# A change to a kernel

A Trainium2 kernel in Tile for eight cores. Each change is traced through the code before it is run; then its result is given, and at the end why.

## The inputs

From the reference program:

~~~python
D_MODEL = 2048
BATCH = 1
SEQ = 256
DEPTH = 1
HEAD_DIM = 128
N_HEAD_SLOTS = 8
DILATED_GROUPS = ((128, 1), (512, 4), (2048, 16))
N_GROUPS = len(DILATED_GROUPS)
ATTN_WIDTH = N_HEAD_SLOTS * HEAD_DIM
POOL_WINDOWS = (2, 4, 8, 16)
N_POOL_GROUPS = len(POOL_WINDOWS)
POOL_WIDTH = D_MODEL // 2
POOL_GROUP = POOL_WIDTH // N_POOL_GROUPS
N_BRANCHES = 2
SPLIT_SIZES = (N_GROUPS * ATTN_WIDTH,
               N_GROUPS * ATTN_WIDTH,
               N_GROUPS * ATTN_WIDTH,
               ATTN_WIDTH,
               POOL_WIDTH,
               POOL_WIDTH,
               N_BRANCHES * D_MODEL)
IN_WIDTH = sum(SPLIT_SIZES)
DEEPNORM_ALPHA = (2.0 * DEPTH) ** 0.25
DEEPNORM_BETA = (8.0 * DEPTH) ** -0.25
LN_EPS = 1e-5
NEG_INF = -1e30
kernel_name = "hybrid_dilated_attn_pool_gated_deepnorm"
_drawn_inputs = setup_float32
def setup_float32(seed: int = 0) -> dict:
    key = jax.random.key(0)
    ks = jax.random.split(key, 11)
    f32 = jnp.float32
    x = jax.random.normal(ks[0], (BATCH, SEQ, D_MODEL), f32)
    w_in = jax.random.normal(ks[1], (DEPTH, D_MODEL, IN_WIDTH), f32) * D_MODEL ** -0.5
    b_gate = jax.random.normal(ks[2], (DEPTH, N_BRANCHES * D_MODEL), f32) * 0.02
    w_pool = jax.random.normal(ks[3], (DEPTH, N_POOL_GROUPS, POOL_GROUP, POOL_GROUP), f32) * POOL_GROUP ** -0.5
    pool_scale = 1.0 + 0.02 * jax.random.normal(ks[4], (DEPTH, POOL_WIDTH), f32)
    w_proj_attn = jax.random.normal(ks[5], (DEPTH, ATTN_WIDTH, D_MODEL), f32) * ATTN_WIDTH ** -0.5 * DEEPNORM_BETA
    w_proj_pool = jax.random.normal(ks[6], (DEPTH, POOL_WIDTH, D_MODEL), f32) * POOL_WIDTH ** -0.5 * DEEPNORM_BETA
    w_out = jax.random.normal(ks[7], (DEPTH, D_MODEL, D_MODEL), f32) * D_MODEL ** -0.5 * DEEPNORM_BETA
    ln_gamma = 1.0 + 0.02 * jax.random.normal(ks[8], (DEPTH, D_MODEL), f32)
    ln_beta = 0.02 * jax.random.normal(ks[9], (DEPTH, D_MODEL), f32)
    return {"x": x, "w_in": w_in, "b_gate": b_gate, "w_pool": w_pool, "pool_scale": pool_scale,
            "w_proj_attn": w_proj_attn, "w_proj_pool": w_proj_pool, "w_out": w_out,
            "ln_gamma": ln_gamma, "ln_beta": ln_beta}
def setup_float32(seed=0):
    import zlib
    import numpy as np
    out = dict(_drawn_inputs(seed))
    spreads = {}
    factors = {'b_gate': 8.0,
     'pool_scale': 8.0,
     'w_proj_attn': 3.109,
     'ln_gamma': 2.862,
     'ln_beta': 2.783}
    for name, (base, spread) in spreads.items():
        noise = np.random.default_rng([zlib.crc32(name.encode()), seed]).standard_normal(out[name].shape)
        drawn = base * np.exp(spread * noise) if base else spread * noise
        out[name] = __import__('jax').numpy.asarray(drawn.astype(out[name].dtype))
    for name, factor in factors.items():
        out[name] = (out[name] * factor).astype(out[name].dtype)
    return out
def setup_inputs():
    return {k: jnp.asarray(v).astype(jnp.bfloat16) for k, v in setup_float32(0).items()}
~~~

## The kernel

This version passes the check below.

~~~python
import concourse.bass as bass
import concourse.tile as tile
from concourse import mybir
from concourse.libnrt import (
    TRN2_NUM_CORES_PER_NODE as NODE,
    PhysicalAddress,
    get_dma_mask_from_physical,
    logical_to_physical_core_id,
)
F32 = mybir.dt.float32
BF16 = mybir.dt.bfloat16
I32 = mybir.dt.int32
ACTF = mybir.ActivationFunctionType
ALU = mybir.AluOpType
AX = mybir.AxisListType
ET = mybir.EngineType
ALPHA = 2.0 ** 0.25
EPS = 1e-5
SCALE = 128.0 ** -0.5
ALLC = ("core_a", "core_b", "hbm")
def input_shard_spec():
    return {
        "w_pool": (None, ("core_a", "core_b"), None, "hbm"),
        "pool_scale": (None, ALLC),
        "w_proj_attn": (None, None, ALLC),
        "w_proj_pool": (None, None, ALLC),
        "w_out": (None, None, ALLC),
        "ln_gamma": (None, ALLC),
        "ln_beta": (None, ALLC),
    }
def kernel(tc, ins, outs):
    nc = tc.nc
    x, w_in, out = ins["x"], ins["w_in"], outs[0]
    wcol = w_in[0].rearrange("(k p) (n c) -> p k n c", p=128, c=256)
    with (
        tc.sbuf_pool(name="sb", bufs=1) as sb,
        tc.sbuf_pool(name="wp", bufs=4) as wp,
        tc.psum_pool(name="ps", bufs=1) as ps,
        tc.manual_schedule(engines={ET.PE, ET.SP, ET.Activation, ET.Pool, ET.DVE}),
    ):
        def S(shape, dt, name):
            return sb.tile(shape, dt, name=name)
        def P(shape, dt, tag, name):
            return ps.tile(shape, dt, name=name, tag=tag)
        mm = nc.tensor.matmul
        x_sb = [S([128, 2, 256], BF16, f"x{i}") for i in range(2)]
        xT = [S([128, 2, 256], BF16, f"xT{i}") for i in range(2)]
        xq = S([128, 128], BF16, "xq")
        xTq = S([128, 128], BF16, "xTq")
        every_q = S([128, 8, 128], BF16, "every_q")
        xo = S([128, 256], BF16, "xo")
        xTo = S([128, 256], BF16, "xTo")
        xTh = S([128, 256], BF16, "xTh")
        every_x = S([128, 8, 2, 128], BF16, "every_x")
        xTp = S([128, 8, 2, 128], BF16, "xTp")
        xres = S([128, 2, 256], BF16, "xres")
        wpool = S([128, 2, 128], BF16, "wpool")
        gam = S([128, 256], BF16, "gam")
        bet = S([128, 256], BF16, "bet")
        prm = S([128, 5], BF16, "prm")
        cmf = S([128, 2, 4, 256], BF16, "cmf")
        va = S([128, 2, 2, 128], BF16, "va")
        vb = S([128, 2, 128], BF16, "vb")
        uo = S([128, 2, 128], BF16, "uo")
        pks = S([128, 2, 256], BF16, "pks")
        every_ya = S([128, 8, 256], BF16, "every_ya")
        every_yp = S([128, 8, 256], BF16, "every_yp")
        every_m = [[S([128, 8, 128], BF16, f"every_m{j}{t}") for t in range(2)] for j in range(2)]
        every_st = [S([128, 8, 6], F32, f"every_st{t}") for t in range(2)]
        every_o = [[S([128, 2, 256], BF16, f"every_o{t}{d}") for d in range(4)] for t in range(2)]
        shared = [every_q, every_x, cmf, va, vb, uo, pks, every_ya, every_yp, *every_m[0], *every_m[1], *every_st, *every_o[0], *every_o[1]]
        ident = S([128, 128], BF16, "ident")
        ones = S([128, 512], BF16, "ones")
        nc.gpsimd.memset(ones[:], 1.0)
        nc.gpsimd.affine_select(ident[:], ones[:, 0:128], [[-1, 128]], ALU.is_equal, 0.0, base=0, channel_multiplier=1)
        def ld_x(eng, i):
            eng.dma_start(out=x_sb[i][:], in_=x[0, :, i * 256:(i + 1) * 256].rearrange("(t p) c -> p t c", p=128))
        def arms(engines):
            for arm in tc.SwitchCoreId(engines, n=4 * NODE):
                phys = [logical_to_physical_core_id(lg, arm.node_id_4 & 1, trn_type="TRN2") for lg in range(NODE)]
                lg = phys.index(arm.pa.phys)
                yield arm, phys, lg, lg % 8
        wdma = nc.sync.dma_start
        w0 = [wp.tile([128, 4, 2, 256] if i == 2 else [128, 2, 4, 256], BF16, name=("cm0", "cm1", "tm0", "cm2")[i], tag="w") for i in range(4)]
        ld_x(nc.sync, 0)
        for arm, phys, lg, rank in arms([ET.SP]):
            p_, h_ = divmod(rank, 2)
            c0, cz = h_ * 12 + p_, h_ * 8 + 36 + p_
            def static_cm(i, w):
                for kk in range(2):
                    wdma(out=w[:, kk, 0:3, :], in_=wcol[:, 2 * i + kk, c0:c0 + 9:4, :])
                wdma(out=w[:, :, 3, :], in_=wcol[:, 2 * i:2 * i + 2, cz, :])
            w = w0[0]
            wdma(out=w[:, 0, 0:3, :], in_=wcol[:, 0, c0:c0 + 9:4, :])
            wdma(out=w[:, :, 3, :], in_=wcol[:, 0:2, cz, :])
            ld_x(nc.sync, 1)
            wdma(out=xq[:], in_=x[0, h_ * 128:h_ * 128 + 128, 512 + p_ * 128:640 + p_ * 128])
            wdma(out=w[:, 1, 0:3, :], in_=wcol[:, 1, c0:c0 + 9:4, :])
            static_cm(1, w0[1])
            wdma(out=xo[:], in_=x[0, h_ * 128:h_ * 128 + 128, 1024 + p_ * 256:1280 + p_ * 256])
            for kk in (0, 2):
                for b, n in enumerate((h_ * 4 + 28 + p_, h_ * 16 + 24 + p_)):
                    wdma(out=w0[2][:, kk:kk + 2, b, :], in_=wcol[:, kk:kk + 2, n, :])
            static_cm(2, w0[3])
        pid = nc.sync.partition_id()
        pair = pid // 2
        hb = pid % 2
        wt = dict(zip((("cm", 0), ("cm", 1), ("tm", 0), ("cm", 2)), w0))
        def ld_cm(i):
            w = wt["cm", i] = wp.tile([128, 2, 4, 256], BF16, name=f"cm{i}", tag="w")
            for kk in range(2):
                wdma(out=w[:, kk, 0:3, :], in_=wcol[:, 2 * i + kk, bass.ds(hb * 12 + pair, 3, step=4), :])
                if kk == 0:
                    wdma(out=w[:, :, 3, :], in_=wcol[:, 2 * i:2 * i + 2, bass.ds(hb * 8 + 36 + pair, 1), :].rearrange("p k n c -> p k (n c)"))
        def ld_tm(i):
            w = wt["tm", i] = wp.tile([128, 4, 2, 256], BF16, name=f"tm{i}", tag="w")
            wdma(out=w[:, :, 0, :], in_=wcol[:, 4 * i:4 * i + 4, bass.ds(hb * 4 + 28 + pair, 1), :].rearrange("p k n c -> p k (n c)"))
            wdma(out=w[:, :, 1, :], in_=wcol[:, 4 * i:4 * i + 4, bass.ds(hb * 16 + 24 + pair, 1), :].rearrange("p k n c -> p k (n c)"))
        def ld_g(i):
            w = wt["g", i] = wp.tile([128, 4, 2, 256], BF16, name=f"g{i}", tag="w")
            return [
                wdma(out=w[:, :, b, :], in_=wcol[:, 4 * i:4 * i + 4, bass.ds(pid + 48 + 8 * b, 1), :].rearrange("p k n c -> p k (n c)"))
                for b in range(2)]
        def ld_p(i):
            w = wt["p", i] = S([128, 8, 256], BF16, "p1") if i == 1 else wp.tile([128, 8, 256], BF16, name=f"p{i}", tag="w")
            src = (ins["w_proj_attn"][0], ins["w_proj_pool"][0], ins["w_out"][0, 0:1024], ins["w_out"][0, 1024:2048])[i]
            v = src.rearrange("(r p) d -> p r d", p=128)
            n = 4 if i < 2 else 2
            return [wdma(out=w[:, h:h + n, :], in_=v[:, h:h + n, :]) for h in range(0, 8, n)]
        def ld_small(i):
            if i == 0:
                for a in range(2):
                    wdma(out=wpool[:, a], in_=ins["w_pool"][0, 0, a * 128:(a + 1) * 128])
                for b in range(2):
                    wdma(out=prm[:, 2 * b:2 * b + 2],
                         in_=ins["b_gate"][0, b * 2048:(b + 1) * 2048].rearrange("(h j c) -> c h j", h=8, c=128)[:, bass.ds(pid, 1), :].rearrange("c h j -> c (h j)"))
                wdma(out=prm[:, 4:5], in_=ins["pool_scale"][0].rearrange("(c a) -> c a", a=1))
            elif i == 1:
                wdma(out=xres[:], in_=x[0].rearrange("(t p) (h c) -> p t h c", p=128, h=8)[:, :, bass.ds(pid, 1), :].rearrange("p t h c -> p t (h c)"))
            else:
                return [wdma(out=gam[:], in_=ins["ln_gamma"][0].partition_broadcast(128)),
                        wdma(out=bet[:], in_=ins["ln_beta"][0].partition_broadcast(128))]
        loads = [(ld_cm, i) for i in range(3, 8)] + [(ld_tm, i) for i in range(1, 4)] + [
            (ld_g, 0), (ld_g, 1), (ld_small, 0), (ld_g, 2), (ld_g, 3), (ld_p, 0), (ld_p, 1), (ld_p, 2), (ld_small, 1), (ld_p, 3)]
        def after(dmas, insts):
            for d in dmas:
                for i in insts:
                    tc.add_manual_dep(d.ins, i.ins.name, mybir.DependencyInfo(mybir.DependencyClass.Sync, mybir.DependencyReason.DATA),
                                      reason="keep the DMA queues free for an exchange")
        def load_next():
            nxt = loads.pop(0)
            dmas = nxt[0](*nxt[1:])
            if loads and loads[0][0] is ld_small:
                load_next()
            return dmas
        vpid = nc.vector.partition_id()
        Di = [S([128, 256], I32, f"Di{b}") for b in range(2)]
        for b in range(2):
            nc.gpsimd.iota(Di[b][:], [[-1, 256]], base=b, channel_multiplier=2)
        Ei = S([128, 128], I32, "Ei")
        nc.gpsimd.iota(Ei[:], [[-1, 128]], base=0, channel_multiplier=1)
        obi = S([128, 256], I32, "obi")
        nc.gpsimd.iota(obi[:], [[1, 256]], base=1, channel_multiplier=0)
        Bi = [S([128, 256], I32, f"Bi{b}") for b in range(2)]
        for b in range(2):
            nc.gpsimd.iota(Bi[b][:], [[1, 256]], base=-128 * b, channel_multiplier=-1)
        epst = S([128, 1], F32, "epst")
        nc.gpsimd.memset(epst[:], 4 * EPS)
        w4 = S([128, 4], F32, "w4")
        for g, w in enumerate((2, 4, 8, 16)):
            nc.gpsimd.memset(w4[:, g:g + 1], float(w))
        Df = S([128, 256], F32, "Df")
        mask = S([128, 2, 512], F32, "mask")
        ge = S([128, 256], F32, "ge")
        tmpi = S([128, 128], I32, "tmpi")
        tmpf = S([128, 256], F32, "tmpf")
        wv = S([128, 1], F32, "wv")
        rc = S([128, 256], F32, "rc")
        band = [S([128, 256], BF16, f"band{b}") for b in range(2)]
        Bf = S([128, 256], F32, "Bf")
        b1 = S([128, 256], F32, "b1")
        def const_a(b):
            nc.vector.tensor_copy(Df[:], Di[b][:])
            nc.vector.tensor_scalar(tmpf[:], Df[:], 128.0, None, ALU.is_le)
            nc.vector.scalar_tensor_tensor(mask[:, b, 0:256], Df[:], 0.0, tmpf[:], ALU.is_ge, ALU.mult)
        def const_b():
            nc.vector.tensor_copy(Df[:, 0:128], Ei[:])
            nc.vector.tensor_scalar(ge[:, 0:128], Df[:, 0:128], 0.0, None, ALU.is_ge)
            for g in (1, 2):
                nc.vector.tensor_scalar(tmpi[:], Ei[:], (0, 1, 7)[g], None, ALU.bitwise_and)
                nc.vector.tensor_copy(tmpf[:, 0:128], tmpi[:])
                nc.vector.scalar_tensor_tensor(mask[:, 0, 128 + g * 128:256 + g * 128], tmpf[:, 0:128], 0.0, ge[:, 0:128], ALU.is_equal, ALU.mult)
        def const_c():
            nc.vector.tensor_copy(mask[:, 1, 256:512], mask[:, 0, 256:512])
            nc.vector.tensor_scalar(mask[:], mask[:], 1e30, -1e30, ALU.mult, ALU.add)
            nc.vector.tensor_copy(wv[:], w4[:, bass.ds(vpid // 2, 1)])
            nc.vector.tensor_copy(rc[:], obi[:])
            nc.vector.tensor_scalar(rc[:], rc[:], wv[:], None, ALU.min)
            nc.vector.reciprocal(rc[:], rc[:])
        def const_d(b):
            nc.vector.tensor_copy(Bf[:], Bi[b][:])
            nc.vector.tensor_scalar(b1[:], Bf[:], wv[:], None, ALU.is_lt)
            nc.vector.scalar_tensor_tensor(b1[:], Bf[:], 0.0, b1[:], ALU.is_ge, ALU.mult)
            nc.vector.tensor_tensor(b1[:], b1[:], rc[:], ALU.mult)
            nc.vector.scalar_tensor_tensor(band[b][:], Bf[:], 0.0, b1[:], ALU.is_equal, ALU.subtract)
        consts = [lambda: const_a(0), lambda: const_a(1), const_b, const_c, lambda: const_d(0), lambda: const_d(1)]
        with tc.collective(replica_groups=[list(range(8))], shared_outs=[t[:] for t in shared], sems=10) as cc:
            done = cc.sems[9]
            sent, sources = [], []
            def bcast(dst, src, k):
                inc = cc.remote_dma_broadcast_einops(dst, src, remote_sem=cc.sems[k], repeat="R p f -> S p R f", local_sem=done)
                sent.append(nc.gpsimd.remote_dma_broadcast_local_sem_inc)
                sources.append(src)
                cc.wait_inc(cc.sems[k], inc, acquire=[dst])
            def pair_exchange(k, plan, acquire):
                for arm in tc.SwitchCoreId([ET.Pool], n=4 * NODE):
                    phys = [logical_to_physical_core_id(lg, arm.node_id_4 & 1, trn_type="TRN2") for lg in range(NODE)]
                    lg = phys.index(arm.pa.phys)
                    moves = plan(lg % 2)
                    trs, used = [], 0
                    for to_mate, n, src, dst in moves:
                        pd = phys[lg ^ 1] if to_mate else phys[lg]
                        engines = ((1 << n) - 1) << used
                        used += n
                        assert get_dma_mask_from_physical(arm.pa.phys, pd) & engines == engines
                        pa = PhysicalAddress.from_phys(pd)
                        trs.append(bass.RemoteDMATransfer(
                            dma_engine_mask=engines, srcs=[src],
                            dsts=[bass.Dst(dst, rid=pa.rid, pnc=pa.pnc, write_sem=cc.sems[k].sem)],
                            alu_op=bass.HOSTGEN_ALU_COPY))
                    cc.remote_dma_fused(trs, local_sem=done)
                sent.append(16)
                sources.extend(src for _, _, src, _ in moves)
                cc.wait_inc(cc.sems[k], 16, acquire=acquire)
            px1 = P([128, 256], BF16, "b3", "px1k")
            pcm = [P([128, 2, 256], F32, f"b{s}", f"pcm{s}") for s in range(4)]
            po2 = [P([128, 256], F32, f"b{6 + t}", f"pout{t}") for t in range(2)]
            def xpose(i):
                px = P([128, 2, 256], BF16, "b5", f"px{i}")
                for kk in range(2):
                    for t in range(2):
                        nc.tensor.transpose(px[:, kk, t * 128:(t + 1) * 128], x_sb[i][:, t, kk * 128:(kk + 1) * 128], ident[:])
                nc.vector.tensor_copy(xT[i][:], px[:])
            px0 = [P([128, 128], BF16, f"b{4 + t}", f"px0{t}") for t in range(2)]
            def xpose0(kk, t, dst):
                nc.tensor.transpose(dst, x_sb[0][:, t, kk * 128:(kk + 1) * 128], ident[:])
            def xTk(k):
                if k < 4:
                    return xT[k // 2][:, k % 2, :]
                if k < 8:
                    return every_q[:, 2 * (k - 4):2 * (k - 4) + 2, :].rearrange("p a b -> p (a b)")
                p, kk = divmod(k - 8, 2)
                return every_x[:, 2 * p:2 * p + 2, kk, :]
            def xTt(k, t):
                return every_x[:, k // 2 * 2 - 8 + t, k % 2, :] if k >= 8 else xTk(k)[:, t * 128:(t + 1) * 128]
            def xTpar(k, par):
                if k < 4:
                    return xT[k // 2][:, k % 2, par::2]
                if k < 8:
                    return xTk(k)[:, par::2]
                return xTp[:, k - 8, par, :]
            def qshare():
                pxq = P([128, 128], BF16, "b4", "pxq")
                nc.tensor.transpose(pxq[:], xq[:], ident[:])
                nc.scalar.copy(xTq[:], pxq[:])
                bcast(every_q[:], xTq[:], 0)
            def xshare():
                pxo = P([128, 256], BF16, "b4", "pxo")
                for kk in range(2):
                    nc.tensor.transpose(pxo[:, kk * 128:(kk + 1) * 128], xo[:, kk * 128:(kk + 1) * 128], ident[:])
                nc.vector.tensor_copy(xTh[:], pxo[:])
            def xsend(mm_op):
                after([nc.vector.tensor_copy(xTo[:], xTh[:])], [mm_op])
                bcast(every_x[:].rearrange("p r k t -> p r (k t)"), xTo[:], 1)
            def run_consts(n):
                for _ in range(min(n, len(consts))):
                    consts.pop(0)()
            def warm(t, stop):
                mm(po2[t][:], ones[:, 0:128], ones[:, 0:256], start=True, stop=stop)
            for i in range(8):
                warm(i % 2, i < 6)
            nc.scalar.preload_act_table(ACTF.Exp)
            for t in range(2):
                xpose0(0, t, px0[t][:])
                (nc.scalar.copy if t else nc.vector.tensor_copy)(xT[0][:, 0, t * 128:(t + 1) * 128], px0[t][:])
            for t in range(2):
                xpose0(1, t, px1[:, t * 128:(t + 1) * 128])
            nc.vector.tensor_copy(xT[0][:, 1, :], px1[:])
            ptm = [P([128, 2, 2, 128], F32, f"b{4 + t}", f"ptm{t}") for t in range(2)]
            def tm_mm(i, ks=range(4)):
                for kk in ks:
                    k = 4 * i + kk
                    for t in range(2):
                        for b, xt in enumerate((xTpar(k, t), xTt(k, t))):
                            op = mm(ptm[t][:, b].rearrange("p a b -> p (a b)"), xt, wt["tm", i][:, kk, b],
                                    start=(k == 0 and b == 0), stop=(k == 15 and b == 1))
                return op
            for i in range(8):
                for kk in range(2):
                    if i == 0 and kk == 1:
                        qshare()
                        xpose(1)
                    if i == 1 and kk == 1:
                        xshare()
                    if i == 0 and kk == 0:
                        for t in range(2):
                            for s in range(4):
                                for h in range(2):
                                    mm(pcm[s][:, h, t * 128:(t + 1) * 128], w0[0][:, 0, s, h * 128:(h + 1) * 128], xT[0][:, 0, t * 128:(t + 1) * 128],
                                       start=(t == 0 and h == 0), stop=False)
                        continue
                    for s in range(4):
                        for h in range(2):
                            mm(pcm[s][:, h, :], wt["cm", i][:, kk, s, h * 128:(h + 1) * 128], xTk(2 * i + kk),
                               start=False, stop=(i == 7 and kk == 1 and h == 1))
                run_consts(1)
                if i >= 4:
                    for k in (2 * i, 2 * i + 1):
                        nc.scalar.copy(xTp[:, k - 8].rearrange("p b (h i) -> p b h i", h=2), xTk(k).rearrange("p h (i b) -> p b h i", b=2))
                if i < 7:
                    load_next()
                if i == 1:
                    xsend(tm_mm(0))
                    load_next()
            cms = S([128, 2, 4, 256], BF16, "cms")
            def by_parity(ap):
                return ap.rearrange("p a (i b) -> p a b i", b=2)
            after(load_next(), [(nc.vector.tensor_copy if s % 2 == 0 else nc.scalar.copy)(
                cms[:, :, s, :].rearrange("p a (b i) -> p a b i", b=2) if s in (1, 2) else cms[:, :, s, :],
                by_parity(pcm[s][:]) if s in (1, 2) else pcm[s][:]) for s in range(4)])
            pair_exchange(2, lambda h: [
                (True, 8, cms[:, 1 - h].rearrange("p a b -> p (a b)"), cmf[:, h].rearrange("p a b -> p (a b)")),
                (False, 8, cms[:, h].rearrange("p a b -> p (a b)"), cmf[:, h].rearrange("p a b -> p (a b)")),
            ], [cmf[:]])
            tm_mm(1)
            load_next()
            tm_mm(2, range(0, 2))
            sc = [P([128, 512], F32, f"b{2 + par}", f"sc{par}") for par in range(2)]
            for par in range(2):
                mm(sc[par][:, 0:256], cmf[:, 0, 0, par::2], cmf[:, 1, 0, :], start=True, stop=False)
                for g in (1, 2):
                    own = slice(par * 128, par * 128 + 128)
                    mm(sc[par][:, 128 + g * 128:256 + g * 128], cmf[:, 0, g, own], cmf[:, 1, g, own], start=False, stop=(g == 2))
            tm_mm(2, range(2, 4))
            load_next()
            tm_mm(3)
            sm = [S([128, 512], F32, f"sm{par}") for par in range(2)]
            mx = S([128, 2], F32, "mx")
            e = [S([128, 512], BF16, f"e{par}") for par in range(2)]
            den = S([128, 2], F32, "den")
            rden = S([128, 2], F32, "rden")
            def softmax(par):
                nc.vector.scalar_tensor_tensor(sm[par][:], sc[par][:], SCALE, mask[:, par, :], ALU.mult, ALU.add)
                nc.vector.tensor_reduce(mx[:, par:par + 1], sm[par][:], AX.X, ALU.max, negate=True)
                nc.scalar.activation(e[par][:], sm[par][:], ACTF.Exp, bias=mx[:, par:par + 1], accum_out=den[:, par:par + 1])
            def normalize(par):
                nc.vector.reciprocal(rden[:, par:par + 1], den[:, par:par + 1])
                nc.vector.tensor_scalar(e[par][:], e[par][:], rden[:, par:par + 1], None, ALU.mult)
            softmax(0)
            softmax(1)
            normalize(0)
            tms = [S([128, 2, 2, 128], BF16, f"tms{i}") for i in range(2)]
            tms_copies = [(nc.vector.tensor_copy if t == 0 else nc.scalar.copy)(tms[i][:, :, t, :], ptm[t][:, i]) for i in range(2) for t in range(2)]
            after(load_next()[1:], tms_copies[2:])
            def flat(ap):
                return ap.rearrange("p a b -> p (a b)")
            def plan_tm(h):
                moves = []
                for m in (True, False):
                    for i, dst in enumerate((va[:, 1], uo[:]) if h else (va[:, 0], vb[:])):
                        moves.append((m, 4, flat(tms[i][:, 1 - h if m else h]), flat(dst)))
                return moves
            pair_exchange(3, plan_tm, [va[:], vb[:], uo[:]])
            normalize(1)
            tz = S([128, 2, 256], F32, "tz")
            nc.scalar.activation(tz[:], cmf[:, :, 3, :], ACTF.Tanh, scale=0.5)
            sz = S([128, 2, 256], F32, "sz")
            nc.vector.scalar_tensor_tensor(sz[:], tz[:], 1.0, cmf[:, :, 3, :], ALU.add, ALU.mult)
            pg = [P([128, 2, 256], F32, f"b{j}", f"pg{j}") for j in range(2)]
            last_load = []
            def gate_mm(ks):
                for k in ks:
                    if k in (4, 10, 12):
                        last_load[:] = load_next()
                    for j in range(2):
                        for b in range(2):
                            mm(pg[j][:, b, :], wt["g", k // 4][:, k % 4, b, j * 128:(j + 1) * 128], xTk(k),
                               start=(k == 0 and b == 0), stop=(k == 15 and b == 1))
            gate_mm(range(0, 4))
            pt = [P([128, 3, 128], BF16, f"b{2 + par}", f"pt{par}") for par in range(2)]
            pt1 = P([128, 2, 64], F32, "b5", "pt1")
            at = S([128, 2, 3, 128], BF16, "at")
            at1 = S([128, 2, 64], BF16, "at1")
            for par in range(2):
                for g in range(3):
                    own = slice(0, 128) if g == 0 else slice(128 + g * 128, 256 + g * 128)
                    nc.tensor.transpose(pt[par][:, g, :], e[par][:, own], ident[:])
                (nc.scalar.copy if par else nc.vector.tensor_copy)(at[:, par], pt[par][:])
            for par in range(2):
                mm(pt1[:, par, :], e[par][:, 128:256], ident[:, 64:128], start=(par == 0), stop=(par == 1))
            nc.vector.tensor_copy(at1[:], pt1[:])
            hprm = S([128, 5], F32, "hprm")
            nc.vector.tensor_scalar(hprm[:], prm[:], 0.5, None, ALU.mult)
            gate_mm(range(4, 6))
            pp = P([128, 256], F32, "b4", "pp")
            mm(pp[:, 0:128], uo[:, 0, :], band[0][:, 0:128], start=True, stop=False)
            mm(pp[:, 128:256], uo[:, 1, :], band[1][:, 128:256], start=False, stop=False)
            mm(pp[:, 128:144], uo[:, 0, :], band[0][:, 128:144], start=False, stop=True)
            pk = S([128, 256], BF16, "pk")
            pk_op = nc.scalar.mul(pk[:], pp[:], -1.0)
            pair_exchange(8, lambda h: [(m, 8, pk[:], pks[:, h]) for m in (True, False)], [pks[:]])
            after(load_next(), [pk_op])
            po = P([128, 256], F32, "b5", "po")
            pov = po[:].rearrange("p (b i) -> p b i", b=2)
            mm(pov, vb[:, 0, :], at[:, :, 0, :], start=True, stop=False)
            mm(pov[:, :, 64:128], vb[:, 1, :], at1[:], start=False, stop=False)
            for g in (1, 2):
                for par in range(2):
                    mm(po[:, par * 128:par * 128 + 128], va[:, g - 1, par, :], at[:, par, g, :],
                       start=False, stop=(g == 2 and par == 1))
            ya = S([128, 256], BF16, "ya")
            def in_order(ap):
                return ap.rearrange("p (i b) -> p b i", b=2)
            nc.vector.scalar_tensor_tensor(in_order(ya[:]), pov, 0.5, in_order(sz[:, 0, :]), ALU.mult, ALU.mult)
            bcast(every_ya[:], ya[:], 4)
            gate_mm(range(6, 10))
            py = P([128, 256], F32, "b2", "py")
            for a in range(2):
                mm(py[:], wpool[:, a, :], pks[:, a, :], start=(a == 0), stop=(a == 1))
            yp = S([128, 256], BF16, "yp")
            yp_op = nc.vector.scalar_tensor_tensor(yp[:], py[:], hprm[:, 4:5], sz[:, 1, :], ALU.mult, ALU.mult)
            bcast(every_yp[:], yp[:], 5)
            gate_mm(range(10, 12))
            after(last_load, [yp_op])
            gate_mm(range(12, 16))
            assert not loads
            tg = [S([128, 2, 256], F32, f"tg{j}") for j in range(2)]
            for j in range(2):
                for b in range(2):
                    nc.scalar.activation(tg[j][:, b, :], pg[j][:, b, :], ACTF.Tanh, bias=hprm[:, 2 * b + j:2 * b + j + 1], scale=0.5)
            nc.scalar.preload_act_table(ACTF.Abs_reciprocal_sqrt)
            pa = [[P([128, 128], F32, (("b5", "b4"), ("b0", "b5"))[t][j], f"pa{j}{t}") for t in range(2)] for j in range(2)]
            pb = [[P([128, 128], F32, (("b3", "b2"), ("b1", "b3"))[t][j], f"pb{j}{t}") for t in range(2)] for j in range(2)]
            ma = [[S([128, 128], F32, f"ma{j}{t}") for t in range(2)] for j in range(2)]
            mb = [[S([128, 128], F32, f"mb{j}{t}") for t in range(2)] for j in range(2)]
            mg = [[S([128, 128], BF16, f"mg{j}{t}") for t in range(2)] for j in range(2)]
            for t in range(2):
                nc.scalar.mul(po2[t][:], xres[:, t, :], 2 * ALPHA)
            for t in range(2):
                tk = slice(t * 128, (t + 1) * 128)
                for j in range(2):
                    for r in range(8):
                        mm(pa[j][t][:], wt["p", 0][:, r, j * 128:(j + 1) * 128], every_ya[:, r, tk], start=(r == 0), stop=(r == 7))
                    nc.vector.scalar_tensor_tensor(ma[j][t][:], tg[j][:, 0, tk], 1.0, pa[j][t][:], ALU.add, ALU.mult)
                    for r in range(8):
                        mm(pb[j][t][:], wt["p", 1][:, r, j * 128:(j + 1) * 128], every_yp[:, r, tk], start=(r == 0), stop=(r == 7))
                    nc.vector.scalar_tensor_tensor(mb[j][t][:], tg[j][:, 1, tk], 1.0, pb[j][t][:], ALU.add, ALU.mult)
                    mg_op = nc.vector.tensor_tensor(mg[j][t][:], mb[j][t][:], ma[j][t][:], ALU.add)
                    if t == j == 0:
                        after(last_load[2:], [mg_op])
                    bcast(every_m[j][t][:], mg[j][t][:], (0, 1, 6, 7)[2 * t + j])
            after(ld_small(2), [mg_op])
            y = [S([128, 256], F32, f"y{t}") for t in range(2)]
            st6 = [S([128, 6], F32, f"st6{t}") for t in range(2)]
            mv = [S([128, 2], F32, f"mv{t}") for t in range(2)]
            rs = [S([128, 1], F32, f"rs{t}") for t in range(2)]
            yb = [S([128, 256], BF16, f"yb{t}") for t in range(2)]
            for t in range(2):
                for j in range(2):
                    for r in range(8):
                        row = 2 * r + j
                        mm(po2[t][:], every_m[j][t][:, r, :], wt["p", 2 + row // 8][:, row % 8, :],
                           start=False, stop=(j == 1 and r == 7))
            seen = [S([128, 1], F32, f"seen{t}") for t in range(2)]
            def stats(t):
                nc.vector.bn_stats(st6[t][:], po2[t][:])
                bcast(every_st[t][:], st6[t][:], 4 + 4 * t)
            def see_stats(t):
                nc.vector.tensor_copy(seen[t][:], st6[t][:, 0:1])
            def aggr(t):
                nc.vector.bn_aggr(mv[t][:], every_st[t][:].rearrange("p a b -> p (a b)"))
                nc.scalar.activation(rs[t][:], mv[t][:, 1:2], ACTF.Abs_reciprocal_sqrt, bias=epst[:])
            def center(t):
                nc.vector.scalar_tensor_tensor(y[t][:], po2[t][:], mv[t][:, 0:1], gam[:], ALU.subtract, ALU.mult)
            def see_rs(t):
                nc.vector.tensor_copy(seen[t][:], rs[t][:])
            def finish(t, cols=slice(0, 256)):
                dst = every_o[t][0][:, 0, cols] if rank == 0 else yb[t][:, cols]
                nc.vector.scalar_tensor_tensor(dst, y[t][:, cols], rs[t][:], bet[:, cols], ALU.mult, ALU.add)
            pieces = ((slice(0, 112), slice(112, 256)), (slice(0, 64), slice(64, 256)))
            for arm, phys, lg, rank in arms([ET.Pool, ET.DVE, ET.Activation]):
                pd = phys[lg - rank]
                d, r = divmod(rank, 2)
                pa_ = PhysicalAddress.from_phys(pd)
                def send(t, cols=slice(0, 256)):
                    if rank == 0:
                        return
                    cc.remote_dma_fused([bass.RemoteDMATransfer(
                        dma_engine_mask=get_dma_mask_from_physical(arm.pa.phys, pd), srcs=[yb[t][:, cols]],
                        dsts=[bass.Dst(every_o[t][d][:, r, cols], rid=pa_.rid, pnc=pa_.pnc, write_sem=cc.sems[4 * t + d].sem)],
                        alu_op=bass.HOSTGEN_ALU_COPY)], local_sem=done)
                    mine.append(bin(get_dma_mask_from_physical(arm.pa.phys, pd)).count("1"))
                    mine_from.append(yb[t][:, cols])
                n_sent, n_sources, mine, mine_from = len(sent), len(sources), [], []
                stats(0)
                see_stats(0)
                aggr(0)
                center(0)
                see_rs(0)
                finish(0, pieces[0][0])
                send(0, pieces[0][0])
                stats(1)
                finish(0, pieces[0][1])
                send(0, pieces[0][1])
                see_stats(1)
                aggr(1)
                center(1)
                see_rs(1)
                for cols in pieces[1]:
                    finish(1, cols)
                    send(1, cols)
                cc.wait_inc(done, sum(sent) + sum(mine), acquire_for_writing=sources + mine_from, block_collective=True)
                del sent[n_sent:], sources[n_sources:]
                if rank == 0:
                    for t in range(2):
                        for dd in range(4):
                            total = sum(bin(get_dma_mask_from_physical(phys[lg + 2 * dd + i], pd)).count("1") for i in range(2) if dd or i)
                            cc.wait_inc(cc.sems[4 * t + dd], 2 * total, acquire=[every_o[t][dd][:]])
            for arm in tc.SwitchCoreId([ET.SP, ET.Pool], n=4 * NODE):
                phys = [logical_to_physical_core_id(lg, arm.node_id_4 & 1, trn_type="TRN2") for lg in range(NODE)]
                if phys.index(arm.pa.phys) % 8 == 0:
                    for t in range(2):
                        for d in (0, 2, 1, 3):
                            (nc.gpsimd if d == 1 else nc.sync).dma_start(
                                out=out[0, t * 128:(t + 1) * 128, d * 512:(d + 1) * 512],
                                in_=every_o[t][d][:].rearrange("p a b -> p (a b)"))
~~~

## The check

Each version is built for the chip and then run in the instruction-level simulator with its race detector on. The run must end, and the outputs must be finite and agree with the reference within bounds. A version can fail by a data race, a semaphore race, a deadlock, NaN or inf, wrong values, a read of memory that it has not written, or a refusal by the build. The simulator fills memory that was never written with NaN and refuses most reads of bytes that still belong to an earlier tile. Tile gives a tile its slot at its first write; tiles of one tag take their slots in the order in which the code first writes them, while other ready work may be reordered; a deadlock over slots is found when the kernel is built.

## Change 1, to the kernel above

~~~diff
--- before.py
+++ after.py
@@ -25,8 +25,6 @@
         "w_proj_attn": (None, None, ALLC),
         "w_proj_pool": (None, None, ALLC),
         "w_out": (None, None, ALLC),
-        "ln_gamma": (None, ALLC),
-        "ln_beta": (None, ALLC),
     }
 def kernel(tc, ins, outs):
     nc = tc.nc
@@ -57,6 +55,8 @@
         wpool = S([128, 2, 128], BF16, "wpool")
         gam = S([128, 256], BF16, "gam")
         bet = S([128, 256], BF16, "bet")
+        gam3 = S([128, 512], BF16, "gam3")
+        bet3 = S([128, 512], BF16, "bet3")
         prm = S([128, 5], BF16, "prm")
         cmf = S([128, 2, 4, 256], BF16, "cmf")
         va = S([128, 2, 2, 128], BF16, "va")
@@ -68,7 +68,8 @@
         every_m = [[S([128, 8, 128], BF16, f"every_m{j}{t}") for t in range(2)] for j in range(2)]
         every_st = [S([128, 8, 6], F32, f"every_st{t}") for t in range(2)]
         every_o = [[S([128, 2, 256], BF16, f"every_o{t}{d}") for d in range(4)] for t in range(2)]
-        shared = [every_q, every_x, cmf, va, vb, uo, pks, every_ya, every_yp, *every_m[0], *every_m[1], *every_st, *every_o[0], *every_o[1]]
+        every_z = S([128, 2, 256], BF16, "every_z")
+        shared = [every_z, every_q, every_x, cmf, va, vb, uo, pks, every_ya, every_yp, *every_m[0], *every_m[1], *every_st, *every_o[0], *every_o[1]]
         ident = S([128, 128], BF16, "ident")
         ones = S([128, 512], BF16, "ones")
         nc.gpsimd.memset(ones[:], 1.0)
@@ -138,8 +139,11 @@
             elif i == 1:
                 wdma(out=xres[:], in_=x[0].rearrange("(t p) (h c) -> p t h c", p=128, h=8)[:, :, bass.ds(pid, 1), :].rearrange("p t h c -> p t (h c)"))
             else:
-                return [wdma(out=gam[:], in_=ins["ln_gamma"][0].partition_broadcast(128)),
-                        wdma(out=bet[:], in_=ins["ln_beta"][0].partition_broadcast(128))]
+                dmas = []
+                for own, far, src in ((gam, gam3, ins["ln_gamma"]), (bet, bet3, ins["ln_beta"])):
+                    dmas.append(wdma(out=own[:], in_=src[0].rearrange("(h c) -> h c", h=8)[bass.ds(pid, 1), :].rearrange("h c -> (h c)").partition_broadcast(128)))
+                    dmas.append(wdma(out=far[:], in_=src[0, 1536:2048].partition_broadcast(128)))
+                return dmas
         loads = [(ld_cm, i) for i in range(3, 8)] + [(ld_tm, i) for i in range(1, 4)] + [
             (ld_g, 0), (ld_g, 1), (ld_small, 0), (ld_g, 2), (ld_g, 3), (ld_p, 0), (ld_p, 1), (ld_p, 2), (ld_small, 1), (ld_p, 3)]
         def after(dmas, insts):
@@ -471,6 +475,9 @@
                         row = 2 * r + j
                         mm(po2[t][:], every_m[j][t][:, r, :], wt["p", 2 + row // 8][:, row % 8, :],
                            start=False, stop=(j == 1 and r == 7))
+            mvl = S([128, 2, 2], F32, "mvl")
+            nb = S([128, 2], F32, "nb")
+            u3 = S([128, 2, 256], BF16, "u3")
             seen = [S([128, 1], F32, f"seen{t}") for t in range(2)]
             def stats(t):
                 nc.vector.bn_stats(st6[t][:], po2[t][:])
@@ -492,15 +499,17 @@
                 pd = phys[lg - rank]
                 d, r = divmod(rank, 2)
                 pa_ = PhysicalAddress.from_phys(pd)
+                def push(src, dst, k):
+                    mask = get_dma_mask_from_physical(arm.pa.phys, pd)
+                    cc.remote_dma_fused([bass.RemoteDMATransfer(
+                        dma_engine_mask=mask, srcs=[src],
+                        dsts=[bass.Dst(dst, rid=pa_.rid, pnc=pa_.pnc, write_sem=cc.sems[k].sem)],
+                        alu_op=bass.HOSTGEN_ALU_COPY)], local_sem=done)
+                    mine.append(bin(mask).count("1"))
+                    mine_from.append(src)
                 def send(t, cols=slice(0, 256)):
-                    if rank == 0:
-                        return
-                    cc.remote_dma_fused([bass.RemoteDMATransfer(
-                        dma_engine_mask=get_dma_mask_from_physical(arm.pa.phys, pd), srcs=[yb[t][:, cols]],
-                        dsts=[bass.Dst(every_o[t][d][:, r, cols], rid=pa_.rid, pnc=pa_.pnc, write_sem=cc.sems[4 * t + d].sem)],
-                        alu_op=bass.HOSTGEN_ALU_COPY)], local_sem=done)
-                    mine.append(bin(get_dma_mask_from_physical(arm.pa.phys, pd)).count("1"))
-                    mine_from.append(yb[t][:, cols])
+                    if rank:
+                        push(yb[t][:, cols], every_o[t][d][:, r, cols], 4 * t + d)
                 n_sent, n_sources, mine, mine_from = len(sent), len(sources), [], []
                 stats(0)
                 see_stats(0)
@@ -510,27 +519,47 @@
                 finish(0, pieces[0][0])
                 send(0, pieces[0][0])
                 stats(1)
+                if d == 3:
+                    nc.vector.bn_aggr(mvl[:, 0, :], st6[1][:])
+                    nc.vector.tensor_scalar(yb[1][:], po2[1][:], mvl[:, 0, 0:1], None, ALU.subtract)
+                    push(yb[1][:], every_z[:, r, :], 7)
                 finish(0, pieces[0][1])
                 send(0, pieces[0][1])
                 see_stats(1)
                 aggr(1)
-                center(1)
-                see_rs(1)
-                for cols in pieces[1]:
-                    finish(1, cols)
-                    send(1, cols)
+                if rank == 0:
+                    for i in range(2):
+                        nc.vector.bn_aggr(mvl[:, i, :], every_st[1][:, 6 + i, :])
+                if d < 3:
+                    center(1)
+                if rank == 0:
+                    nc.vector.tensor_scalar(nb[:], mvl[:, :, 0], mv[1][:, 0:1], rs[1][:], ALU.subtract, ALU.mult)
+                    finish(1)
+                    cc.wait_inc(cc.sems[7], sum(bin(get_dma_mask_from_physical(phys[lg + 6 + i], pd)).count("1") for i in range(2)), acquire=[every_z[:]])
+                    nc.scalar.activation(u3[:, 0, :], every_z[:, 0, :], ACTF.Identity, bias=nb[:, 0:1], scale=rs[1][:])
+                    nc.vector.tensor_scalar(u3[:, 1, :], every_z[:, 1, :], rs[1][:], nb[:, 1:2], ALU.mult, ALU.add)
+                    u3f = u3[:].rearrange("p a b -> p (a b)")
+                    nc.vector.tensor_tensor(u3f, u3f, gam3[:], ALU.mult)
+                    nc.vector.tensor_tensor(every_o[1][3][:].rearrange("p a b -> p (a b)"), u3f, bet3[:], ALU.add)
+                elif d < 3:
+                    see_rs(1)
+                    for cols in pieces[1]:
+                        finish(1, cols)
+                        send(1, cols)
                 cc.wait_inc(done, sum(sent) + sum(mine), acquire_for_writing=sources + mine_from, block_collective=True)
                 del sent[n_sent:], sources[n_sources:]
                 if rank == 0:
                     for t in range(2):
                         for dd in range(4):
                             total = sum(bin(get_dma_mask_from_physical(phys[lg + 2 * dd + i], pd)).count("1") for i in range(2) if dd or i)
-                            cc.wait_inc(cc.sems[4 * t + dd], 2 * total, acquire=[every_o[t][dd][:]])
+                            if t == 0 or dd < 3:
+                                cc.wait_inc(cc.sems[4 * t + dd], 2 * total, acquire=[every_o[t][dd][:] if dd else every_o[t][dd][:, 1, :]])
             for arm in tc.SwitchCoreId([ET.SP, ET.Pool], n=4 * NODE):
                 phys = [logical_to_physical_core_id(lg, arm.node_id_4 & 1, trn_type="TRN2") for lg in range(NODE)]
                 if phys.index(arm.pa.phys) % 8 == 0:
-                    for t in range(2):
-                        for d in (0, 2, 1, 3):
-                            (nc.gpsimd if d == 1 else nc.sync).dma_start(
-                                out=out[0, t * 128:(t + 1) * 128, d * 512:(d + 1) * 512],
-                                in_=every_o[t][d][:].rearrange("p a b -> p (a b)"))
+                    for t, d, a, n in ((0, 0, 0, 2), (0, 2, 0, 2), (0, 1, 0, 2), (0, 3, 0, 2),
+                                       (1, 0, 0, 1), (1, 0, 1, 1), (1, 1, 0, 2), (1, 3, 0, 2), (1, 2, 0, 2)):
+                        c = d * 512 + a * 256
+                        (nc.gpsimd if d == 1 else nc.sync).dma_start(
+                            out=out[0, t * 128:(t + 1) * 128, c:c + n * 256],
+                            in_=every_o[t][d][:, a:a + n, :].rearrange("p a b -> p (a b)"))
~~~

### Trace

1. The hunks, in order.
- `input_shard_spec`: the `ln_gamma` and `ln_beta` entries go, so each core holds all 2048 values.
- New SBUF: `gam3` and `bet3` [128, 512] BF16, `every_z` [128, 2, 256] BF16 (in `shared`), `mvl`, `nb` and `u3`.
- `ld_small(2)`: four DMAs instead of two, an own slice by `pid` and columns 1536:2048.
- `send`: its body moves into `push(src, dst, k)`.
- After `stats(1)`: ranks 6 and 7 (`d == 3`) subtract their local mean and push to `every_z[:, r, :]` on `cc.sems[7]`.
- Rank 0: finishes row tile 1 for itself, and after waiting on sem 7 for ranks 6 and 7.
- Final waits: the `t=1, dd=3` wait goes, and `d=0` acquires only half 1.
- Output: the row-tile-1 DMA for d=0 is split in two, and the others are reordered.

2. Loads. `src[0].rearrange("(h c) -> h c", h=8)` gives [8, 256]. `bass.ds(pid, 1)` picks 256 values and the broadcast fills [128, 256], matching `gam`. `src[0, 1536:2048]` is 512 values, matching `gam3`. Ranks 6 and 7 own columns 1536:1792 and 1792:2048, so half i of `gam3` belongs to rank 6+i. `after(ld_small(2), [mg_op])` iterates a list of four, and all five SBUF operands involved are whole tiles. The shapes agree.

3. Space. New bytes per partition: 1024 for each of `gam3`, `bet3`, `every_z` and `u3`, plus 16 and 8. That is about 4.1 KiB. The big existing items (about 72 KiB of tiles and weights up to `p1`, then masks, softmax tiles, gates and mixes, roughly 50 KiB) come to about 122 KiB against roughly 208 KiB usable. There is no pressure.

4. Does the algebra hold? A sender writes z = po2 - m_local. Rank 0 forms nb = (m_local - mean) * rs and u = z*rs + nb = (po2 - mean)*rs. Then u*gam3 + bet3 equals the old `center` plus `finish`. `mvl[:, i, :]` on rank 0 comes from `every_st[1][:, 6 + i, :]`, the same six numbers that rank 6+i aggregated. A few bf16 roundings are added, and nothing grows. The values are correct if the data arrive in time.

5. Operands. `tensor_scalar` reads `po2[1]` in PSUM as its only tensor input and writes SBUF. The pointer scalars `mv[1][:, 0:1]` and `rs[1][:]` are both F32. The Identity activation takes a pointer bias and a pointer scale, which the Trainium skill allows; it also places copy-like cheap functions in every table set. The final `tensor_tensor` operands are [128, 512] on all sides. These are legal.

6. First writers. `yb[1]` on ranks 6 and 7 is written once, with z, and pushed once. Those ranks skip `center(1)`, `finish(1)` and `send(1)`, so nothing overwrites the DMA source. `every_o[1][3]` was filled by ranks 6 and 7 and is now filled by rank 0's DVE across all 512 columns. `every_o[1][0][:, 0, :]` comes from `finish(1)`, and half 1 from rank 1. Every output column has a writer.

7. Counts. Each row tile 0 transfer still has two pieces, so `2 * total` stands for t=0. For t=1 and dd<3, `pieces[1]` has two slices, so the factor is again right. The z transfer is one push per rank, and its wait sums one mask for i=0 and one for i=1. The removed `t=1, dd=3` wait has no increments left behind it. `mine` collects each push for `done`. The counts balance.

8. Which other increments reach sem 7? In the mix loop, `bcast(every_m[j][t][:], mg[j][t][:], (0, 1, 6, 7)[2 * t + j])` gives k=7 for t=1, j=1. All eight ranks therefore increment rank 0's sem 7 with `every_m[1][1]`, and `cc.wait_inc(cc.sems[k], inc, acquire=[dst])` waits for that total. The z push is a second user of sem 7 at the same core. Can a z increment arrive before the first wait has been met?

9. The old order. Ranks 6 and 7 sent `every_o[1][3]` on sem 7 after `aggr(1)`, which reads `every_st[1]` from all ranks. Rank 0's share comes from `bn_stats(st6[1], po2[1])`, and `po2[1]` needs rank 0's matmuls over all of `every_m[1][1]`. So a sem-7 push proved that rank 0's own sem-7 wait had been met.

10. The new order on rank 6: `stats(0)`, `aggr(0)`, `finish(0, ...)`, `stats(1)`, the local `bn_aggr`, the subtraction, then `push(yb[1][:], every_z[:, r, :], 7)`. `aggr(0)` proves only that rank 0 made `st6[0]`, which needs `every_m[0][0]` and `every_m[1][0]`. By the index these are k=0 and k=6 if j, t are read as (0,0) and (1,0).

11. Correction to step 10: `2 * t + j` gives k=0 for t=0, j=0 and k=1 for t=0, j=1, so row tile 0 uses sems 0 and 1, and row tile 1 uses 6 and 7. The point stands: row tile 0 proves nothing about sem 7.

12. Does `stats(1)` on rank 6 help? Its `po2[1]` proves that rank 6 received `every_m[1][1]` from all eight ranks. It does not prove that rank 0 did. Rank 3's broadcast to rank 6 and its copy to rank 0 are separate landings, and the Trainium skill states that nothing orders DMAs across the 16 engines. In `stats(1)`, the broadcast on sem 8 is only issued; the all-rank read of `every_st[1]` is in `aggr(1)`, now after the push.

13. A bad schedule. Rank 3's piece reaches rank 6 but is late at rank 0. Rank 6 completes its matmuls, `bn_stats` and subtraction, and pushes z. Rank 0's sem 7 then climbs from z while rank 3's increments are missing. The `every_m[1][1]` wait can be met by the wrong increments, and PE may read an unwritten slice. Could Pool order close this, if rank 0's earlier waits sat on the Pool queue ahead of its `every_st[0]` broadcast? The printed lines attach the wait to `acquire=[dst]` and show no blocking on Pool. Only the final `done` wait carries `block_collective=True`. The engine that waits is not shown.

14. Remaining places. `every_z` has its own bytes, so no older tile's data is in the way. The `every_z` wait precedes both reads. The output DMAs follow local writes through tile dependencies. None of these adds a fault.

15. Weighing: shapes, counts, operands and arithmetic hold. The z push reuses sem 7 but now precedes `aggr(1)`, the only step that proved rank 0 past its earlier wait on that semaphore. The forecast is a semaphore race on `cc.sems[7]` at rank 0, with the unseen placement of the wait as the main doubt.

Verdict before the run: it fails with a semaphore race (chance of passing: 21 in 100).

### Result

The version failed with a semaphore race.

~~~text
concourse.bass_interp.WorkerRaceCondition: Worker process crashed during simulation: 1 (exit code 1)
Worker 1 raised bass_rust.SemaphoreRace: core 7 (I-10623) increments semaphore 108:collective_7_88 from 16 to 24 and is ordered neither after PE (I-39651)'s wait for it >= 16 nor after core 0 (I-10532) (incremented it to 2), core 1 (I-10532) (incremented it to 4), core 2 (I-10532) (incremented it to 6), core 4 (I-10532) (incremented it to 8), core 6 (I-10532) (incremented it to 10), core 3 (I-10532) (incremented it to 12), core 7 (I-10532) (incremented it to 14), core 5 (I-10532) (incremented it to 16), which that wait counted: on hardware it may land first and be what that wait saw instead.
~~~

## Why change 1 failed

Another version passed the same check. Against the failing version:

~~~diff
--- before.py
+++ after.py
@@ -208,7 +208,7 @@
             nc.vector.tensor_tensor(b1[:], b1[:], rc[:], ALU.mult)
             nc.vector.scalar_tensor_tensor(band[b][:], Bf[:], 0.0, b1[:], ALU.is_equal, ALU.subtract)
         consts = [lambda: const_a(0), lambda: const_a(1), const_b, const_c, lambda: const_d(0), lambda: const_d(1)]
-        with tc.collective(replica_groups=[list(range(8))], shared_outs=[t[:] for t in shared], sems=10) as cc:
+        with tc.collective(replica_groups=[list(range(8))], shared_outs=[t[:] for t in shared], sems=11) as cc:
             done = cc.sems[9]
             sent, sources = [], []
             def bcast(dst, src, k):
@@ -522,7 +522,7 @@
                 if d == 3:
                     nc.vector.bn_aggr(mvl[:, 0, :], st6[1][:])
                     nc.vector.tensor_scalar(yb[1][:], po2[1][:], mvl[:, 0, 0:1], None, ALU.subtract)
-                    push(yb[1][:], every_z[:, r, :], 7)
+                    push(yb[1][:], every_z[:, r, :], 10)
                 finish(0, pieces[0][1])
                 send(0, pieces[0][1])
                 see_stats(1)
@@ -535,7 +535,7 @@
                 if rank == 0:
                     nc.vector.tensor_scalar(nb[:], mvl[:, :, 0], mv[1][:, 0:1], rs[1][:], ALU.subtract, ALU.mult)
                     finish(1)
-                    cc.wait_inc(cc.sems[7], sum(bin(get_dma_mask_from_physical(phys[lg + 6 + i], pd)).count("1") for i in range(2)), acquire=[every_z[:]])
+                    cc.wait_inc(cc.sems[10], sum(bin(get_dma_mask_from_physical(phys[lg + 6 + i], pd)).count("1") for i in range(2)), acquire=[every_z[:]])
                     nc.scalar.activation(u3[:, 0, :], every_z[:, 0, :], ACTF.Identity, bias=nb[:, 0:1], scale=rs[1][:])
                     nc.vector.tensor_scalar(u3[:, 1, :], every_z[:, 1, :], rs[1][:], nb[:, 1:2], ALU.mult, ALU.add)
                     u3f = u3[:].rearrange("p a b -> p (a b)")
~~~

The cause is two uses of one semaphore, the second ordered neither after the wait of the first nor after the increments which that wait counted. `bcast(every_m[j][t][:], mg[j][t][:], (0, 1, 6, 7)[2 * t + j])` puts `every_m[1][1]` on `cc.sems[7]`: eight cores add 2 each, and PE waits for >= 16 before reading it. The change adds `push(yb[1][:], every_z[:, r, :], 7)`, which for core 7 adds 8 (16 to 24).

That push needs only the sender's own `po2[1]`, so only the sender's copy of `every_m[1][1]` need be complete. In the passing kernel the sem-7 sends followed `aggr(1)`. It reads rank 0's statistics, which rank 0 makes from `po2[1]` after its own PE wait.

The deciding rule is the message's: the increment is ordered neither after the wait nor after the increments it counted. The repair's `sems=11` and the two moves to index 10 give z its own semaphore. That cures the fault.

On hardware the values could come out wrong (not run). The message says the increment may land first on hardware, and the Trainium skill's DMA page says nothing orders DMAs across engines and reports stale reads when two in-flight DMAs share a semaphore. PE could then read an `every_m[1][1]` slice that has not landed.

The trace in hindsight. Steps 8 to 13 decided it; step 12, that rank 6's complete copy says nothing about rank 0's, is the core. False: step 2, "all five SBUF operands": the destinations are four, `gam`, `gam3`, `bet`, `bet3`. Step 3, "about 4.1 KiB": 4 × 1024 + 24 = 4120 bytes, 4.02 KiB. Step 8, that `cc.wait_inc` "waits for that total": it only declares the count; the later PE reads wait. Step 10, "k=0 and k=6": row tile 0 uses 0 and 1, as step 11 corrects. Step 13's doubt about the waiting engine was left open; the message names PE, and `bcast` has no `block_collective=True`, so its `cc.wait_inc` does not itself hold Pool. No second fault was named.

To carry over. When a remote send is moved ahead of an exchange that all cores took part in, check whether that exchange was what ordered the send after the receiver's earlier wait on the same semaphore, or after the increments which that wait counted; the sender's own complete copy proves neither.
